# A change to a kernel

A Trainium2 kernel in raw Bass. Each change is traced through the code before it is run; then its result is given, and at the end why.

## The inputs

From the reference program:

~~~python
D_MODEL = 1024
BATCH = 1
SEQ = 256
DEPTH = 2
BLOCK = 128
EPS = 1e-6
ROPE_BASE = 10000.0
MLA_HEADS = 8
MLA_NOPE = 64
MLA_ROPE = 32
MLA_V = 64
MLA_Q_RANK = 384
MLA_KV_RANK = 256
SB_HEADS = 8
SB_DIM = 64
RET_HEADS = 8
RET_DK = 64
RET_DV = 64
BRANCH_WIDTH = 512
N_BRANCH = 3
D_FF = 4 * D_MODEL
IN_SIZES = (MLA_Q_RANK, MLA_KV_RANK, MLA_ROPE,
            SB_HEADS * SB_DIM, SB_HEADS * SB_DIM, SB_HEADS * SB_DIM,
            RET_HEADS * RET_DK, RET_HEADS * RET_DK, RET_HEADS * RET_DV, RET_HEADS * RET_DV,
            N_BRANCH * D_MODEL)
D_IN = sum(IN_SIZES)
HEAD_DIM = 64
GROUP_W = D_MODEL // 4
MIX_W = 4 * GROUP_W
DIFF_HEADS = GROUP_W // HEAD_DIM
DIFF_QK_DIM = HEAD_DIM // 2
CONV_W = GROUP_W
CONV_KERNEL = 31
GMLP_HEADS = GROUP_W // HEAD_DIM
GMLP_W = GROUP_W
CHUNK = 128
FOX_HEADS = GROUP_W // HEAD_DIM
FOX_W = GROUP_W
D_FF_2 = ((8 * D_MODEL // 3 + 127) // 128) * 128
Q_BLOCK = 128
N_MOD = 9
NEG_INF = -1e30
DIFF_Q0 = 0
GMLP0 = CONV0 + 2 * CONV_W
def setup_inputs(seed=0):
    out = dict(first_inputs(seed))
    for name, value in second_inputs(seed + 1).items():
        if name != "x":
            out[name + "_2"] = value
    return out
def setup_inputs(seed=0):
    import zlib
    import numpy as np
    out = dict(_drawn_inputs(seed))
    spreads = {}
    factors = {'mla_q_norm_g': 8.0,
     'mla_kv_norm_g': 8.0,
     'ret_norm_g': 7.299,
     'final_norm_g': 2.767,
     'diff_qk_g_2': 8.0,
     'diff_lambda_2': 8.0,
     'diff_out_g_2': 7.388,
     'conv_b_2': 8.0,
     'conv_norm_g_2': 7.107,
     'conv_norm_b_2': 35.542,
     'gmlp_norm_g_2': 8.0,
     'gmlp_norm_b_2': 40.193,
     'gmlp_bs_2': 3.734,
     'fox_qk_g_2': 8.0,
     'fox_fb_2': 33.44}
    for name, (base, spread) in spreads.items():
        noise = np.random.default_rng([zlib.crc32(name.encode()), seed]).standard_normal(out[name].shape)
        drawn = base * np.exp(spread * noise) if base else spread * noise
        out[name] = __import__('jax').numpy.asarray(drawn.astype(out[name].dtype))
    for name, factor in factors.items():
        out[name] = (out[name] * factor).astype(out[name].dtype)
    return out
~~~

## The kernel

This version passes the check below. Parts that the changes do not touch are left out, as marked.

~~~python
import collections
import math
import numpy as np
import concourse.bass as bass
from concourse import mybir
F32 = mybir.dt.float32
F32R = mybir.dt.float32r
I32 = mybir.dt.int32
ACT = mybir.ActivationFunctionType
ALU = mybir.AluOpType
AX = mybir.AxisListType
P = 128
T = 256
D = 1024
KT = D // P
LAYERS = 2
EPS = 1e-6
CH = 2048
SPLIT = 1024
# ... lines 20 to 24 left out
MOD = 9 * D // P
ADA_Q = 4
ADA_W = 9 * D // ADA_Q
# ... lines 28 to 61 left out
for _j in range(FF_TILES):
    GROUPS1 = GROUPS1 + [(f"up{_j}", "A")]
    if _j % 4 == 0 and _j > 0:
        GROUPS1 = GROUPS1 + [(f"ada{_j // 4 - 1}", "V")]
# ... lines 66 to 81 left out
PIECES_OUT = ((0, 0), (1, 0), (0, 1), (1, 1))
# ... lines 83 to 91 left out
class Plan(Stage):
    def __init__(self, kind, l, chunks, groups, prev=None, x_before=0):
# ... lines 94 to 100 left out
        self.split = [n for n, k in chunks if k == "r"]
        self.split_index = {n: i for i, n in enumerate(self.split)}
        self.raw_before = [prev.raw_before[s] + prev.uses[s] if prev else 0 for s in range(RAW)]
        self.split_before = prev.split_before + len(prev.split) if prev else 0
        names = [n for n, _ in groups]
        self.counted = [n for n in self.split if n not in names and n not in CLOSES and n not in SUMS]
        self.split_at = {}
        for i, name in enumerate(self.split):
            if i < 2:
                continue
            event = before = self.split[i - 2]
# ... lines 112 to 125 left out
        self.counts.update({"act_freed": count["A"], "vec_freed": count["V"], "high_a": len(self.split), "high_b": len(self.split)})
# ... lines 127 to 131 left out
ENDS = {
    "setup": {"rstd_ready": 2, "xn_ready": 4},
    1: {"a_mla": 8, "a_ret": 8, "a_sb": 8, "comb_ready": 4, "cos_done": 6, "cqn_ready": 5, "csq_ready": 3, "down_used": 17,
         "gate_ready": 12, "hH_ready": 16, "h_ready": 16, "key_rope_ready": 1, "latent_rstd": 1, "mix_high": 4, "mix_low": 4,
         "mla_exp": 16, "mla_masked": 8, "mla_p": 16, "mla_rope_ready": 1, "mla_top": 8, "pv_done": 24, "rg_exp": 2,
         "rg_log": 2, "rope_ready": 4, "rot_read": 4, "rstd_ready": 4, "sb_l": 8, "sb_ln": 8, "sb_summed": 8, "sb_w": 8,
         "sb_z": 8, "scored": 24, "softplus_done": 14, "sum_ready": 4, "turned": 8, "uH_ready": 16, "uL_ready": 16,
# ... lines 139 to 141 left out
    2: {"a_copied": 8, "conv_diag": 2, "conv_exp": 2, "conv_log": 1, "conv_normed": 2, "conv_rstd": 1, "conv_sq": 1,
         "conv_step": 46, "do_full": 1, "do_read": 1, "down_used": 23, "fgate_exp": 22, "fgate_log": 22, "fox_l": 1,
         "fox_lf": 1, "gelu_act": 4, "gelu_vec": 6, "gv_ready": 2, "hH_ready": 24, "h_ready": 24, "lam_exp": 1, "lam_sum": 1,
         "ln_rstd": 1, "ln_stat": 1, "mix_high": 4, "mix_low": 4, "o_ready": 6, "o_sq": 2, "p_ready": 8, "pad_zero": 1,
         "pv_done": 8, "row_copied": 6, "row_full": 6, "rstd_ready": 6, "scored": 12, "soft_exp": 24, "softplus_done": 26,
# ... lines 147 to 150 left out
PLANS1, PLANS2 = [], []
for _l in range(LAYERS):
    PLANS1.append(Plan(1, _l, CHUNKS1, GROUPS1, PLANS1[-1] if PLANS1 else None))
for _l in range(LAYERS):
    PLANS2.append(Plan(2, _l, CHUNKS2, GROUPS2, PLANS2[-1] if PLANS2 else PLANS1[-1], 4))
_reached = collections.Counter()
for _stage in [SETUP] + PLANS1 + [FINAL] + PLANS2:
    _stage.base = dict(_reached)
    _reached.update(_stage.ends())
CONST = {}
_at = 0
for _n, _w in (("ident", P), ("ones", P), ("mean64", P), ("mean32", P), ("tri_ge", P), ("tri_le", P), ("rot_mla", P), ("rot_ret", P),
               ("neg_nat", 3 * P), ("neg_tr", 3 * P), ("strict", 3 * P), ("decay", 8 * T), ("freq", 4), ("lam_init", 4), ("select", 48)):
    CONST[_n] = (_at, _w)
    _at += _w
NC = _at
VEC1 = {"mix": (0, 8), "cq": (8, 3), "ckv": (11, 2), "ret": (13, 4), "mlp": (17, 8)}
NV1 = 25
VEC2 = {}
_at = 0
for _n, _w in (("norm", 24), ("ada_b", MOD), ("dqk", 2), ("dout", 1), ("conv_w", 62), ("conv_b", 2), ("cng", 2), ("cnb", 2), ("fqk", 2)):
    VEC2[_n] = (_at, _w)
    _at += _w
NV2 = _at
ROW2 = {"gng": (0, 256), "gnb": (256, 256), "bs": (512, 512), "fb": (1024, 8), "lam": (1032, 128), "wsT": (1160, 512)}
NR2 = 1672
SIGNALS = (
    "y_high", "y_low", "angle_ready", "trig_ready", "temp_act", "temp_vec", "cond_exp", "cond_ready", "ada_last", "row_full", "row_copied", "modx_ready",
    "a_copied", "a_mla", "a_ret", "a_sb", "act_step", "comb_ready", "conv_done", "conv_exp", "conv_normed",
# ... lines 180 to 186 stand in the diff
    "y_copied", "y_ready", "yrstd_ready", "ysq_ready", "z_ready", "z_rstd", "z_sq", "xn_ready", "x_added",
)
class Machine:
    def __init__(self, nc):
        self.nc = nc
        self.now = SETUP
        def sb(name, cols, dt=F32):
            return nc.alloc_sbuf_tensor(name, [P, cols], dt)
        self.raw = sb("raw_weights", RAW * CH)
        self.wH = sb("weights_high", 2 * CH, F32R)
        self.wL = sb("weights_low", 2 * CH, F32R)
        self.x = sb("x", 2 * D)
        self.gain_row = sb("gain_row", D)
        self.mask_r = sb("mask_rounded", 5 * P, F32R)
        self.fox_r = sb("fox_rounded", 16, F32R)
        self.hH = sb("h_high", KT * T, F32R)
        self.hL = sb("h_low", KT * T, F32R)
        self.uH = sb("hidden_high", 2 * 512, F32R)
        self.uL = sb("hidden_low", 2 * 512, F32R)
        self.scratch = sb("scratch", 3072)
        self.work = sb("work", 18432)
        self.consts = sb("consts", NC)
        self.trig = sb("trig", 4 * T)
        self.vec1 = sb("vec1", 2 * NV1)
        self.vec2 = sb("vec2", 2 * NV2)
        self.mods = sb("mods", 2 * MOD)
        self.modx = sb("modx", 2 * 40)
# ... lines 214 to 220 stand in the diff
        self.rows_full = nc.alloc_semaphore("rows_full")
        self.stored = nc.alloc_semaphore("stored")
        self.bank_full = [self.sem(f"bank_full{b}") for b in range(4)]
        self.freed = {"A": self.sem("act_freed"), "V": self.sem("vec_freed"), "X": self.sem("x_ready")}
        self.x_ready = self.freed["X"]
        self.named = {}
        for name in SIGNALS:
            self.named[name] = self.sem(name)
    def sem(self, name):
        return self.nc.alloc_semaphore(name)
    def __getitem__(self, name):
        return self.named[name]
    def enter(self, stage):
        self.now = stage
    def at(self, name, n):
        return self.now.at(name, n)
    def raw_slot(self, plan, name):
        s = plan.index[name] % RAW
        return self.raw[:, s * CH:(s + 1) * CH]
    def halves(self, plan, name):
        b = (plan.split_before + plan.split_index[name]) % 2
        return self.wH[:, b * CH:(b + 1) * CH], self.wL[:, b * CH:(b + 1) * CH]
# ... lines 243 to 250 left out
    def wait_raw(self, eng, plan, name):
        s, n = self.turn(plan, name)
        eng.wait_ge(self.raw_full[s], n * 16)
# ... lines 254 to 256 left out
    def wait_split_first(self, eng, plan, name):
        s, n = self.turn(plan, name)
        eng.wait_ge(self.raw_done[s], n * 2 + 1)
    def wait_full(self, eng, plan, name):
        g = plan.group[name]
        eng.wait_ge(self.bank_full[g % 4], plan.at(f"bank_full{g % 4}", g // 4 + 1))
# ... lines 263 to 277 left out
        elif name in CLOSES:
            self.wait_full(eng, plan, CLOSES[name])
        elif name in SUMS:
# ... lines 281 to 283 left out
def split_high(act, m, plan, i):
    name = plan.split[i]
    raw, (high, _) = m.raw_slot(plan, name), m.halves(plan, name)
    m.wait_raw(act, plan, name)
    if i >= 2:
        m.wait_consumed(act, plan, plan.split[i - 2])
    elif plan.prev is not None:
        m.wait_consumed(act, plan.prev, plan.prev.split[i - 2])
    act.activation(high[:, 0:SPLIT], raw[:, 0:SPLIT], ACT.Copy).then_inc(m["high_a"], 1)
    act.activation(high[:, SPLIT:CH], raw[:, SPLIT:CH], ACT.Copy).then_inc(m["high_b"], 1)
def split_high_half(act, m, plan, i, half):
    name = plan.split[i]
    raw, (high, _) = m.raw_slot(plan, name), m.halves(plan, name)
    if half == 0:
        m.wait_raw(act, plan, name)
        if i >= 2:
            m.wait_consumed(act, plan, plan.split[i - 2])
    c = slice(half * SPLIT, half * SPLIT + SPLIT)
    act.activation(high[:, c], raw[:, c], ACT.Copy).then_inc(m[("high_a", "high_b")[half]], 1)
def split_low_half(dve, m, plan, i, half):
    name = plan.split[i]
    raw, (high, low) = m.raw_slot(plan, name), m.halves(plan, name)
    signal = ("high_a", "high_b")[half]
    c = slice(half * SPLIT, half * SPLIT + SPLIT)
# ... lines 308 to 312 left out
def at_event(split, eng, m, plan, name):
    for i in plan.split_at.get(name, ()):
        split(eng, m, plan, i)
# ... lines 316 to 324 left out
def piece(m, tt, half):
    return slice(tt * D + half * 512, tt * D + half * 512 + 512)
def stat(m, tt, k):
    return m.small[:, 119 + 4 * tt + k:120 + 4 * tt + k]
def softplus(act, m, step, to, z):
    step(act.activation(to, z, ACT.Abs))
    step(act.activation(to, to, ACT.Exp, scale=-1.0))
    act.activation(to, to, ACT.Ln, bias=1.0).then_inc(m["softplus_done"], 1)
def log_sigmoid(dve, m, to, z, n):
    dve.wait_ge(m["softplus_done"], m.at("softplus_done", n))
    return dve.scalar_tensor_tensor(to, z, 0.0, to, ALU.min, ALU.subtract)
def norm_square(act, m, step, s, order, i, power=-0.5):
    tt, half = order[i]
    first = tt not in [t for t, _ in order[:i]]
    c = piece(m, tt, half)
    if s is not None:
        act.wait_ge(m.x_ready, m.at("x_ready", 4 * s + i + 1))
    step(act.activation(h_temp(m)[:, c], m.x[:, c], ACT.Square, accum_out=stat(m, tt, 0 if first else 1)))
    if first:
        step(act.activation(stat(m, tt, 2), stat(m, tt, 0), ACT.Identity, bias=m.small[:, 0:1], scale=1.0 / D))
    else:
        step(act.activation(stat(m, tt, 3), stat(m, tt, 1), ACT.Ln, bias=stat(m, tt, 2), scale=1.0 / D))
        act.activation(stat(m, tt, 3), stat(m, tt, 3), ACT.Exp, scale=power).then_inc(m["rstd_ready"], 1)
# ... lines 348 to 352 left out
def pe_norm(pe, m, plan, s, name, mods=None):
    for tt in range(2):
        for b in range(4):
# ... lines 356 to 359 left out
            for t in (2 * b, 2 * b + 1):
                at = (t % 2) * T + tt * P
                mm = pe.transpose(m.bank(plan, f"{name}_{b}")[:, at:at + P], h_temp(m)[:, tt * D + t * P:tt * D + t * P + P],
# ... lines 363 to 367 left out
def pe_turn_x(pe, m, plan, half, tt, first, n):
    pe.wait_ge(m.x_ready, plan.at("x_ready", PIECES_OUT.index((tt, half)) + 1))
    for t in range(first, first + n):
# ... lines 371 to 374 left out
        mm = pe.transpose(m.bank(plan, name)[:, at:at + P], m.x[:, tt * D + t * P:tt * D + t * P + P], m.const("ident"))
        if tt == 1 and t % 2 == 1:
            mm.then_inc(m.bank_full[plan.group[name] % 4], 1)
def norm_high(act, m, plan, k, name, gain, shift=None):
    def high(t):
# ... lines 380 to 384 left out
        act.activation(m.hH[:, c], modulated(m, t), ACT.Copy).then_inc(m["hH_ready"], 1)
# ... lines 386 to 392 left out
    for b in range(2):
        for t in (2 * b, 2 * b + 1):
            act.activation(modulated(m, t), bank(t), ACT.Identity, bias=shift(t), scale=gain(t)).then_inc(m["temp_act"], 1)
# ... lines 396 to 399 left out
def high_plain(act, m, plan, name, t, gain):
    m.wait_full(act, plan, f"{name}_{t // 2}")
    z = m.bank(plan, f"{name}_{t // 2}")[:, (t % 2) * T:(t % 2 + 1) * T]
    act.activation(m.hH[:, t * T:(t + 1) * T], z, ACT.Copy, scale=gain).then_inc(m["hH_ready"], 1)
# ... lines 404 to 412 left out
def norm_low(dve, m, plan, k, name, gain, shift, weights=None):
# ... lines 414 to 448 left out
def pe_tile(pe, m, plan, name, ft, part):
# ... lines 450 to 452 left out
    wH, wL = m.halves(plan, name)
# ... lines 454 to 456 left out
    for kt in range(4 * part, 4 * part + 4):
# ... lines 458 to 462 left out
def pe_pair(pe, m, plan, name, h_wait=None, between=None):
    pe_begin(pe, m, plan, name)
    wH, wL = m.halves(plan, name)
# ... lines 466 to 480 left out
def pe_tokens(pe, m, plan, name, parts=range(2)):
    wH, wL = m.halves(plan, name)
# ... lines 483 to 496 left out
def pe_down(pe, m, plan, name, j, steps, count):
    wH, wL = m.halves(plan, name)
    def part(tt, half, kt):
        c = slice(kt * D + half * 512, kt * D + half * 512 + 512)
# ... lines 501 to 511 left out
        for kt in range(2):
# ... lines 513 to 517 left out
def hidden_high(act, m, plan, down, j):
# ... lines 519 to 521 left out
    act.activation(m.uH[:, c], hidden(m, j), ACT.Copy).then_inc(m["uH_ready"], 1)
# ... lines 523 to 557 left out
def branch_high(act, m, n):
    for g in range(2):
        act.activation(y_high(m, n, 2 * g, 2), branch_in(m, 4 * n + 2 * g, 2), ACT.Copy).then_inc(m["y_high"], 1)
# ... lines 561 to 573 left out
def ada_acc(m, q):
    return m.work[:, (q % 2) * ADA_W:(q % 2 + 1) * ADA_W]
ADA_SLOTS = 4
def ada_slot(m, i):
    at = (2 * ADA_W, 3 * ADA_W, 10752, 10752 + ADA_W)[i % ADA_SLOTS] if i >= 2 else 6144 + i * ADA_W
    return m.work[:, at:at + ADA_W]
# ... lines 580 to 609 left out
def pe_scores(pe, m, first):
    tasks = (first, first + 1)
# ... lines 612 to 614 left out
    for late in range(2):
# ... lines 616 to 634 left out
        if first >= MLA:
# ... lines 636 to 663 left out
def pe_values(pe, m, first):
    pair, tasks = first // 2, (first, first + 1)
# ... lines 666 to 670 left out
    v = ret_v(m) if first < SB else sb_v(m) if first < MLA else mla_v(m)
# ... lines 672 to 680 left out
def pe_layer1(pe, m, plan):
# ... lines 682 to 684 left out
    if l == 0:
        pe.wait_ge(m.loaded[1], 16)
# ... lines 687 to 704 left out
    for g in range(3):
        name = f"uq{g}"
        pe_begin(pe, m, plan, name)
        for i in range(2):
# ... lines 709 to 711 left out
            w = m.raw_slot(plan, f"uq{n}")
# ... lines 713 to 717 left out
    w = m.raw_slot(plan, "ukv")
# ... lines 719 to 734 left out
        for kt in range(2):
# ... lines 736 to 749 left out
    def branch(n, j, order):
# ... lines 751 to 754 left out
        wH, wL = m.halves(plan, chunk)
# ... lines 756 to 817 left out
def pe_out(pe, m, plan, chunk, group, n, order, between=None):
    half, part = n % 2, n // 2
    name = f"{chunk}{n}"
    wH, wL = m.halves(plan, name)
# ... lines 822 to 847 left out
def mixer_high(act, m, n):
    act.wait_ge(m["o_ready"], m.at("o_ready", 2 * n + 2)) if n < 3 else act.wait_ge(m["y_copied"], m.at("y_copied", 4))
    act.activation(mix_part(m, n)[0], mixed(m, 2 * MIX_ORDER[n], 2), ACT.Copy).then_inc(m["mix_high"], 1)
# ... lines 851 to 854 left out
def pe_mix(pe, m, plan, n, kt, pieces=range(4)):
    name = f"mc{n}"
    wH, wL = m.halves(plan, name)
# ... lines 858 to 866 left out
    for i in pieces:
        tt, half = PIECES_DOWN[i]
        at = kt * T + tt * P
        c = slice(kt * D + half * 512, kt * D + half * 512 + 512)
# ... lines 871 to 876 left out
def mix_high(act, m, source, pair):
    c = slice(2 * pair * T, (2 * pair + 2) * T)
    act.activation(m.hH[:, c], source(m, 2 * pair, 2), ACT.Copy).then_inc(m["mix_high"], 1)
# ... lines 880 to 883 left out
def ada_sums(pe, m, out, q, half):
    blocks = ada_acc(m, q).rearrange("p (b g c) -> p b g c", g=4, c=32)
# ... lines 886 to 888 left out
                       stop=(half == 1), skip_group_check=True)
    return mm
def pe_mod(pe, m, plan, q):
    name = f"ada{q}"
    pe_begin(pe, m, plan, name)
    pe.wait_ge(m["mac_done"], 32 * plan.l + 8 * q + 8)
    ada_sums(pe, m, m.bank(plan, name), q, 0)
    ada_sums(pe, m, m.bank(plan, name), q, 1).then_inc(m.bank_full[plan.group[name] % 4], 1)
def pe_mod_last(pe, m, plan, part):
    if part == 0:
        pe.wait_ge(m["mac_done"], 32 * plan.l + 32)
        pe.wait_ge(m.x_ready, plan.at("x_ready", 5))
    mm = ada_sums(pe, m, m.ps[4], 3, part)
    if part == 1:
        mm.then_inc(m["ada_last"], 1)
def act_layer1(act, m, plan, step, ada):
    l = plan.l
    A = m.freed["A"]
    def full(name):
        m.wait_full(act, plan, name)
        if name in plan.split_index:
            at_event(split_high, act, m, plan, name)
# ... lines 911 to 923 stand in the diff
    for name, t, n in (("cq01", 0, 2), ("cq2kv0", 2, 2), ("kv1pe", 4, 1)):
        full(name)
        act.activation(latent_sq(m, t, n), m.bank(plan, name)[:, 0:n * T], ACT.Square).then_inc(m["csq_ready"], 1)
        act.activation(latent(m, t, 2), m.bank(plan, name)[:, :], ACT.Copy).then_inc(A, 1)
    for g, name in enumerate(("rq0", "rq1", "rk0", "rk1")):
        full(name)
        act.activation(ret_qk(m, 2 * g, 2), m.bank(plan, name)[:, :], ACT.Copy).then_inc(A, 1)
        if l == 0 and g == 1:
            act_angles(act, m)
    full("nc")
    b = m.bank(plan, "nc")
    step(act.activation(m.rs[:, 0:T], b[:, 0:T], ACT.Ln, bias=m.small[:, 0:1], scale=1.0 / 384))
    act.activation(m.rs[:, T:2 * T], b[:, T:2 * T], ACT.Ln, bias=m.small[:, 0:1], scale=1.0 / 256).then_inc(A, 1)
    m.wait_freed(act, plan, "nc")
    act.activation(m.rs[:, :], m.rs[:, :], ACT.Exp, scale=-0.5).then_inc(m["latent_rstd"], 1)
    for g, name in enumerate(("bq0", "bq1", "bk0", "bk1")):
        full(name)
        act.activation(sb_qk(m, 2 * g, 2), m.bank(plan, name)[:, :], ACT.Copy).then_inc(A, 1)
    for g, t in enumerate((ROTATED, 0, 2)):
        name = f"uq{g}"
        m.wait_full(act, plan, name)
        if g == 0:
            act.activation(mla_q(m, t, 2), m.bank(plan, name)[:, :], ACT.Copy).then_inc(A, 1)
        else:
            act.activation(mla_q(m, t), m.bank(plan, name)[:, 0:T], ACT.Copy).then_inc(m.raw_done[plan.index[f"uq{g - 1}"] % RAW], 2)
            act.activation(mla_q(m, t + 1), m.bank(plan, name)[:, T:2 * T], ACT.Copy).then_inc(A, 1)
    for name in ("uq1", "uq2"):
        at_event(split_high, act, m, plan, name)
    for name, v, g in (("bv0", sb_v, 0), ("bv1", sb_v, 1), ("rv0", ret_v, 0), ("rv1", ret_v, 1)):
        full(name)
        act.activation(tiles(v(m), 2)[:, :, g * T:(g + 1) * T], tiles(m.bank(plan, name)[:, :], 2), ACT.Copy).then_inc(A, 1)
# ... lines 955 to 957 left out
    for g in range(2):
        act.wait_ge(m["rg_log"], m.at("rg_log", g + 1))
        act.activation(gates(m, 2 * g, 2), gates(m, 2 * g, 2), ACT.Exp).then_inc(m["rg_exp"], 1)
    def exps(s):
        act.wait_ge(m["mla_top"], m.at("mla_top", s - MLA + 1))
        k, z = 8 + 8 * (s % 2), z_buf(m, s)
        act.activation(z[:, 0:128], z[:, 0:128], ACT.Exp, bias=m.small[:, k + 2:k + 3], scale=MLA_SCALE,
                       accum_out=m.small[:, k + 4:k + 5]).then_inc(m["mla_exp"], 1)
        act.activation(z[:, 128:384], z[:, 128:384], ACT.Exp, bias=m.small[:, k + 3:k + 4], scale=MLA_SCALE,
                       accum_out=m.small[:, k + 5:k + 6]).then_inc(m["mla_exp"], 1)
    for s in range(TASKS + 2):
        if SB <= s < MLA:
# ... lines 970 to 972 left out
            act.activation(z_buf(m, s), score_bank(m, s), ACT.Copy, scale=SB_SCALE).then_inc(m["sb_z"], 1)
# ... lines 974 to 977 left out
            step(act.activation(l_buf(m), l_buf(m), ACT.Exp, scale=-1.0))
            act.activation(l_buf(m), l_buf(m), ACT.Ln, bias=1.0).then_inc(m["sb_l"], 1)
        paired = MLA <= s < TASKS and s % 2 == 0
        if paired:
            gate = f"g{s // 2 - 1}"
            m.wait_full(act, plan, gate)
            split_high_half(act, m, plan, plan.split_at[gate][0], 0)
# ... lines 985 to 992 left out
        elif MLA < s <= TASKS:
            act.wait_ge(m["turned"], m.at("turned", s - MLA))
            act.wait_ge(m["pv_done"], m.at("pv_done", s - 3))
            act.activation(a_buf(m, s - 1), m.ps[6][:, 0:384], ACT.Copy).then_inc(m["a_mla"], 1)
        if paired:
            split_high_half(act, m, plan, plan.split_at[gate][0], 1)
            exps(s + 1)
        if s >= 3 and s % 2 == 1:
            m.wait_freed(act, plan, f"g{s // 2 - 1}")
            act.activation(gates(m, s - 3, 2), gates(m, s - 3, 2), ACT.Exp).then_inc(m["gate_ready"], 1)
        if s >= 3 and s % 2 == 1:
# ... lines 1004 to 1006 left out
            act.activation(branch_in(m, tile), m.ps[7][:, (pair % 2) * T:(pair % 2 + 1) * T], ACT.Copy).then_inc(m["y_copied"], 1)
# ... lines 1008 to 1023 left out
    def after(name, chunk):
        m.wait_full(act, plan, name)
        at_event(split_high, act, m, plan, chunk)
    after("b1_1", "br10")
    after("b1_3", "br11")
    for g in range(2):
        m.wait_full(act, plan, f"yv{g}")
        r = m.scratch[:, 1024 + g * 512:1536 + g * 512]
        act.activation(r, m.bank(plan, f"yv{g}")[:, :], ACT.Ln, bias=m.small[:, 0:1]).then_inc(A, 1)
        m.wait_freed(act, plan, f"yv{g}")
        act.activation(r, r, ACT.Exp, scale=-0.5).then_inc(m["yrstd_ready"], 1)
    act.wait_ge(m["y_ready"], m.at("y_ready", 2))
    branch_high(act, m, 2)
    ada_load(0)
    after("b0_1", "br00")
    after("b0_3", "br01")
    after("b2_1", "br20")
    for j in range(4):
        act.wait_ge(m["comb_ready"], m.at("comb_ready", j + 1))
        mix_high(act, m, comb, j)
        if j == 1:
            after("b2_3", "br21")
    act.wait_ge(m["mix_low"], m.at("mix_low", 4))
    ada_load(1)
    at_event(split_high, act, m, plan, "wc0")
    at_event(split_high, act, m, plan, "wc1")
    at_event(split_high, act, m, plan, "wc2")
    for t in range(KT):
# ... lines 1052 to 1059 stand in the diff
        if not last:
            at_event(split_high, act, m, plan, f"up{j}")
        act.activation(relu_temp(m, j), m.bank(plan, f"up{j}")[:, :], ACT.Relu).then_inc(A, 1)
        m.wait_freed(act, plan, f"up{j}")
        if j >= 2:
            act.wait_ge(m["uL_ready"], m.at("uL_ready", j - 1))
        act.activation(hidden(m, j), relu_temp(m, j), ACT.Square).then_inc(m["u_ready"], 1)
        if 0 < j < FF_TILES - 1:
            at_event(split_high, act, m, plan, f"dn{j - 1}")
        act.wait_ge(m["u_ready"], m.at("u_ready", j + 1))
        hidden_high(act, m, plan, "dn", j)
        if last:
            at_event(split_high, act, m, plan, f"up{j}")
# ... lines 1073 to 1078 stand in the diff
def vec_layer1(dve, m, plan, step):
    l = plan.l
    V = m.freed["V"]
    def g1(name, t=0):
        at = l * NV1 + VEC1[name][0] + t
        return m.vec1[:, at:at + 1]
    split_low_half(dve, m, plan, 0, 0)
    if l == 0:
        dve.wait_ge(m.loaded[2], 16)
    norm_low(dve, m, plan, 0, "n1", lambda t: g1("mix", t), None, 0)
    split_low(dve, m, plan, 1)
    if l > 0:
        vec_mods_last(dve, m, plan.prev, step)
    def full(name):
        m.wait_full(dve, plan, name)
        if name in plan.split_index:
            at_event(split_low, dve, m, plan, name)
    for i, name in enumerate(("cq01", "cq2kv0", "kv1pe", "rq0", "rq1", "rk0", "rk1")):
        full(name)
        if l == 0 and i < 4:
            vec_angles(dve, m, step, i)
    dve.wait_ge(m["latent_rstd"], m.at("latent_rstd", 1))
# ... lines 1101 to 1149 left out
    dve.tensor_tensor(mla_q(m, ROTATED, 2), mla_q(m, ROTATED, 2), t1, ALU.add).then_inc(m["mla_rope_ready"], 1)
    at_event(split_low, dve, m, plan, "uq1")
    for tt in range(2):
        full(f"kv{tt}")
        for i in range(2):
            ins = dve.tensor_copy(mla_v(m)[:, tt * 512 + i * T:tt * 512 + (i + 1) * T],
                                  m.bank(plan, f"kv{tt}")[:, i * T:(i + 1) * T])
            if i == 1:
                ins.then_inc(V, 1)
            elif tt == 1:
                ins.then_inc(m.raw_done[plan.index["ukv"] % RAW], 2)
    at_event(split_low, dve, m, plan, "uq2")
    for name in ("bv0", "bv1", "rv0", "rv1"):
        full(name)
    for g in range(2):
        full(f"rg{g}")
        log_sigmoid(dve, m, gates(m, 2 * g, 2), m.bank(plan, f"rg{g}")[:, :], g + 1).then_inc(m["rg_log"], 1)
    for g in range(2):
        dve.wait_ge(m["rg_exp"], m.at("rg_exp", g + 1))
        dve.tensor_tensor(ret_gate(m, 2 * g, 2), m.bank(plan, f"rg{g}")[:, :], gates(m, 2 * g, 2), ALU.mult).then_inc(V, 1)
    def mac(i):
# ... lines 1171 to 1182 stand in the diff
    def log_weights(i):
        dve.wait_ge(m["sb_summed"], m.at("sb_summed", i - SB + 1))
        step(dve.tensor_tensor(z_buf(m, i), z_buf(m, i), m.ps[6][:, 0:384], ALU.add))
        dve.scalar_tensor_tensor(z_buf(m, i), z_buf(m, i), 0.0, m.const("neg_tr"), ALU.min, ALU.add).then_inc(m["sb_w"], 1)
    def latent_top(s):
        i, z = s - MLA, z_buf(m, s)
        k = 8 + 8 * (s % 2)
        dve.wait_ge(m["scored"], m.at("scored", s + 1))
        if i >= 2:
            dve.wait_ge(m["turned"], m.at("turned", i - 1))
        elif i == 0:
            dve.wait_ge(m["a_sb"], m.at("a_sb", HEADS - 1))
        else:
            dve.wait_ge(m["a_sb"], m.at("a_sb", HEADS))
        dve.tensor_tensor(z, score_bank(m, s), m.const("neg_nat"), ALU.add).then_inc(m["mla_masked"], 1)
        dve.wait_ge(m["mla_masked"], m.at("mla_masked", i + 1))
        dve.tensor_reduce(m.small[:, k:k + 1], z[:, 0:128], AX.X, ALU.max, negate=True)
        step(dve.tensor_reduce(m.small[:, k + 1:k + 2], z[:, 128:384], AX.X, ALU.max, negate=True))
        dve.tensor_scalar(m.small[:, k + 2:k + 4], m.small[:, k:k + 2], MLA_SCALE, None, ALU.mult).then_inc(m["mla_top"], 1)
    def latent_weights(s):
        i, z = s - MLA, z_buf(m, s)
        k = 8 + 8 * (s % 2)
        dve.wait_ge(m["mla_exp"], m.at("mla_exp", 2 * i + 2))
        step(dve.reciprocal(m.small[:, k + 6:k + 8], m.small[:, k + 4:k + 6]))
        dve.tensor_scalar(z[:, 0:128], z[:, 0:128], m.small[:, k + 6:k + 7], None, ALU.mult).then_inc(m["mla_p"], 1)
# ... lines 1208 to 1265 left out
    dve.wait_ge(m["gate_ready"], m.at("gate_ready", 12))
# ... lines 1267 to 1298 left out
    def add_out(i):
        m.wait_full(dve, plan, f"wo{i}")
        c = piece(m, *PIECES_OUT[i])
# ... lines 1302 to 1314 left out
    def mods(q):
        name = f"ada{q}"
# ... lines 1317 to 1442 left out
FOX = 8
FILL2 = {0: ("gv",), 1: ("cx1",), 2: ("fq",), 3: ("fk", "sfq", "cm"), 4: ("ff",), 5: ("sfk", "cv", "gu"), 6: ("gs0", "gs1")}
MIX_ORDER = (1, 2, 0, 3)
DIFF_SCALE = 32 ** -0.5
# ... lines 1447 to 1465 left out
def act_row(act, m, plan, r):
    for half in range(2):
        act.wait_ge(m["row_full"], m.at("row_full", 2 * r + half + 1))
        act.activation(gate_row(m, r)[:, half * 512:half * 512 + 512], row_bank(m, plan, r, half)[:, :],
                       ACT.Copy).then_inc(m["row_copied"], 1)
def pe_layer2(pe, m, plan):
# ... lines 1472 to 1489 left out
    def fill(name):
# ... lines 1491 to 1493 left out
        elif name in plan.split_index and name != "ff":
            pe_pair(pe, m, plan, name)
        elif name == "ff":
            pe_begin(pe, m, plan, name)
            m.wait_split(pe, plan, name)
            wH, wL = m.halves(plan, name)
# ... lines 1500 to 1508 left out
        elif name in ("cx0", "cx1"):
# ... lines 1510 to 1518 left out
        elif name in ("gs0", "gs1"):
# ... lines 1520 to 1546 left out
    def scores(first):
        tasks = (first, first + 1)
        if first >= 2:
            pe.wait_ge(m["soft_exp"], m.at("soft_exp", 2 * first))
# ... lines 1551 to 1558 left out
        def add(to, lhsT, rhs, stop=False):
# ... lines 1560 to 1569 left out
        if first >= FOX:
# ... lines 1571 to 1583 left out
    def values(first):
        pair, heads = first // 2, (first, first + 1)
        if pair >= 1:
            pe.wait_ge(m["y_copied"], m.at("y_copied", pair))
        pe.wait_ge(m["a_copied"], m.at("a_copied", first + 2))
        if first == 4:
            m.wait_freed(pe, plan, "fv")
            pe.wait_ge(m["do_read"], m.at("do_read", 1))
        v = diff_v(m) if first < 4 else fox_v(m)
# ... lines 1593 to 1662 left out
def diag(m, r):
    return m.scratch[:, (r % 2) * D:(r % 2 + 1) * D]
def gate_row(m, r):
    return m.gain_row[:, :] if r == 1 else m.work[:, 1672:1672 + D]
def mod_col(m, k, t):
    return mod(m, m.now.l, 8 * k + t)
def act_layer2(act, m, plan, step, row2):
    l = plan.l
    A = m.freed["A"]
    def full(name):
        m.wait_full(act, plan, name)
        at_event(split_high, act, m, plan, name)
    def norm(k, name):
        norm_high(act, m, plan, k, name, lambda t: modx(m, l)[:, 8 * k + t:8 * k + t + 1], lambda t: mod_col(m, 3 * k, t))
    def ffn(n, before):
        for j in range(FF2_TILES):
# ... lines 1679 to 1686 left out
            act.wait_ge(m["fgate_log"], m.at("fgate_log", before + j + 1))
# ... lines 1688 to 1690 left out
            if 0 < j < FF2_TILES - 1:
                at_event(split_high, act, m, plan, f"fd{n}_{j - 1}")
            hidden_high(act, m, plan, f"fd{n}_", j)
            if j == FF2_TILES - 1:
                at_event(split_high, act, m, plan, f"fd{n}_{j - 1}")
    def head_scale(name, k):
# ... lines 1697 to 1699 left out
        act.activation(head_rs(m, k), head_rs(m, k), ACT.Exp, scale=-0.5).then_inc(m["z_rstd"], 1)
    def head_values(name, k, to):
        full(name)
        act.activation(head_sq(m, k), m.bank(plan, name)[:, :], ACT.Square).then_inc(m["z_sq"], 1)
        act.activation(to, m.bank(plan, name)[:, :], ACT.Copy).then_inc(A, 1)
# ... lines 1705 to 1715 left out
    def extras(s):
        if s == 1:
            m.wait_full(act, plan, "gv")
            act.activation(gmlp_v(m), m.bank(plan, "gv")[:, :], ACT.Copy).then_inc(A, 1)
            gelu_square("gv", 0, gmlp_v(m))
            at_event(split_high, act, m, plan, "gv")
        elif s == 2:
            gelu_softplus(0)
        elif s == 3:
# ... lines 1725 to 1728 left out
            act.activation(fox_qk(m, 2, 2), m.bank(plan, "fk")[:, :], ACT.Copy).then_inc(A, 1)
# ... lines 1730 to 1732 left out
            act.activation(cols(m, STAT + 16, 2), cols(m, STAT + 16, 2), ACT.Exp, scale=-0.5).then_inc(m["ln_rstd"], 1)
            m.wait_freed(act, plan, "cm")
            act.activation(head_sq(m, 1), conv_acc(m, 0, 2), ACT.Square).then_inc(m["conv_sq"], 1)
        elif s == 5:
            head_scale("sfk", 3)
            full("cv")
            act.activation(temp(m)[:, 0:T], m.bank(plan, "cv")[:, 0:T], ACT.Ln, bias=m.small[:, 0:1], scale=1.0 / 256).then_inc(A, 1)
            m.wait_freed(act, plan, "cv")
            act.activation(temp(m)[:, 0:T], temp(m)[:, 0:T], ACT.Exp, scale=-0.5).then_inc(m["conv_rstd"], 1)
            at_event(split_high, act, m, plan, "ff")
            m.wait_freed(act, plan, "ff")
            step(act.activation(cols(m, FOX_L, 8), cols(m, FOX_Y, 8), ACT.Abs))
            step(act.activation(cols(m, FOX_L, 8), cols(m, FOX_L, 8), ACT.Exp, scale=-1.0))
# ... lines 1746 to 1748 left out
        elif s == 6:
            act.wait_ge(m["conv_log"], m.at("conv_log", 1))
            act.activation(conv_gate(m), conv_gate(m), ACT.Exp).then_inc(m["conv_exp"], 1)
            m.wait_full(act, plan, "gu")
            act.activation(gmlp_u(m), m.bank(plan, "gu")[:, :], ACT.Copy).then_inc(A, 1)
            gelu_square("gu", 1, gmlp_u(m))
            mixer_high(act, m, 0)
            at_event(split_high, act, m, plan, "gu")
        elif s == 7:
            gelu_softplus(1)
        elif s == 8:
            gelu_exp(1)
            at_event(split_high, act, m, plan, "fv")
        elif s == 9:
            mixer_high(act, m, 1)
        elif s == 10:
# ... lines 1765 to 1767 left out
            act.activation(head_rs(m, 0), head_rs(m, 0), ACT.Exp, scale=-0.5).then_inc(m["z_rstd"], 1)
            mixer_high(act, m, 2)
            at_event(split_high, act, m, plan, "mc0")
        elif s == 11:
            at_event(split_high, act, m, plan, "mc1")
# ... lines 1773 to 1775 left out
    split_high(act, m, plan, 1)
    ffn(1, 0)
    for i in range(4):
        norm_square(act, m, step, 0, PIECES_DOWN, i)
    act_row(act, m, plan, 1)
    norm(1, "n2")
    at_event(split_high, act, m, plan, f"fd1_{FF2_TILES - 1}")
# ... lines 1783 to 1793 left out
    act.activation(diff_v(m), m.bank(plan, "dv")[:, :], ACT.Copy).then_inc(A, 1)
    head_scale("sdk", 1)
    at_event(split_high, act, m, plan, "dv")
    def exps(i):
# ... lines 1798 to 1804 left out
        scale = DIFF_SCALE if i < FOX else 1.0
        z, b = z_buf(m, i), score_bank(m, i)
        act.activation(z[:, 0:128], b[:, 0:128], ACT.Exp, bias=m.small[:, k + 2:k + 3], scale=scale,
                       accum_out=m.small[:, k + 4:k + 5]).then_inc(m["soft_exp"], 1)
        act.activation(z[:, 128:384], b[:, 128:384], ACT.Exp, bias=m.small[:, k + 3:k + 4], scale=scale,
                       accum_out=m.small[:, k + 5:k + 6]).then_inc(m["soft_exp"], 1)
    for s in range(TASKS2 + 2):
        if s == 8:
            m.wait_full(act, plan, "fv")
            act.activation(fox_v(m), m.bank(plan, "fv")[:, :], ACT.Copy).then_inc(A, 1)
        f = finished(s - 1)
        if f is not None:
# ... lines 1817 to 1819 left out
            act.activation(a_buf(m, f), m.ps[6][:, 0:384], ACT.Copy).then_inc(m["a_copied"], 1)
        if s == 4:
            at_event(split_high, act, m, plan, "fk")
# ... lines 1823 to 1826 left out
        if f is not None and f % 2 == 1:
# ... lines 1828 to 1833 left out
            act.activation(to, m.ps[7][:, (pair % 2) * T:(pair % 2 + 1) * T], ACT.Copy).then_inc(m["y_copied"], 1)
        extras(s)
    mixer_high(act, m, 3)
    at_event(split_high, act, m, plan, "mc2")
    for i in range(4):
        norm_square(act, m, step, 1, PIECES_DOWN, i)
    act_row(act, m, plan, 2)
    norm(2, "n3")
    at_event(split_high, act, m, plan, "mc3")
    ffn(2, FF2_TILES)
    if plan.next is not None:
        split_high(act, m, plan.next, 0)
        for i in range(4):
            norm_square(act, m, step, 2, PIECES_DOWN, i)
def vec_layer2(dve, m, plan, step):
# ... lines 1849 to 1867 left out
    def ffn(n, before):
        for j in range(FF2_TILES):
            e, fg, fu = gate_temp(m, j), f"fg{n}_{j}", f"fu{n}_{j}"
            full(fg)
            log_sigmoid(dve, m, e, m.bank(plan, fg)[:, :], before + j + 1 + (SIGMOIDS2 if before else 0)).then_inc(m["fgate_log"], 1)
# ... lines 1873 to 1911 left out
    def taps(first, n):
        for k in range(PE_TAPS + first, PE_TAPS + first + n):
# ... lines 1914 to 2070 left out
    for s in range(TASKS2 + 2):
# ... lines 2072 to 2082 left out
        elif s == 6:
            split_low_half(dve, m, plan, plan.split_at["ff"][0], 1)
            dve.wait_ge(m["conv_normed"], m.at("conv_normed", 2))
            log_sigmoid(dve, m, conv_gate(m), conv_acc(m, 0, 2), FF2_TILES + 3).then_inc(m["conv_log"], 1)
# ... lines 2087 to 2104 left out
def pool_layer2(pool, m, plan):
    l = plan.l
    def taps(t, first, n):
        at = l * NV2 + VEC2["conv_w"][0] + 31 * t + first
        w = m.vec2[:, at:at + n].unsqueeze(2).to_broadcast([P, n, P])
        pool.tensor_tensor(tiles(conv_diag(m, t, first, n), n), wide(m.const("ident"), n), w, ALU.mult).then_inc(m["conv_diag"], 1)
# ... lines 2111 to 2115 left out
            m.wait_full(pool, plan, name)
            taps(0, 0, 8)
        elif name == "fg1_5":
            m.wait_full(pool, plan, name)
            taps(1, 0, 8)
        elif name == "mo0":
            m.wait_consumed(pool, plan, "mc2")
            diagonal(pool, m, l, 2)
        elif name == "fg2_4" and plan.next is not None:
            m.wait_full(pool, plan, name)
            diagonal(pool, m, l + 1, 0)
        elif name == "n2_0":
            pool.wait_ge(m.rows_full, l * 16 + 16)
            w = tiles(rows(m, "wsT"), 4)
            pool.tensor_tensor(w, w, wide(m.const("tri_le"), 4), ALU.mult).then_inc(m["ws_ready"], 1)
            pool.memset(m.work[:, 3208:3208 + PAD], 0.0)
            pool.memset(m.work[:, 3208 + CW:3208 + CW + PAD], 0.0).then_inc(m["pad_zero"], 1)
TWO_PI = (6.28125, 0.0019350051879882812, 2 * math.pi - 6.28125 - 0.0019350051879882812)
ROUND = 12582912.0
def setup_positions(m):
    return m.work[:, 5 * T:6 * T].bitcast(I32)
def setup_condition(m, n=0):
# ... lines 2138 to 2145 stand in the diff
        for b in m.loaded:
            dve.wait_ge(b, 16)
        step(dve.tensor_copy(pos, setup_positions(m)))
        for k in range(2):
            ins = dve.tensor_scalar(tiles(ang[:, 2 * k * T:(2 * k + 2) * T], 2), wide(pos, 2), m.const("freq")[:, k:k + 1], None, ALU.mult)
        step(ins)
        for k in range(2):
            ins = dve.tensor_scalar(tiles(n, 4)[:, k::2], tiles(ang, 4)[:, k::2], 1.0 / (2 * math.pi), 0.25 - 0.25 * k, ALU.mult, ALU.add)
        step(ins)
    elif part == 1:
        step(dve.tensor_scalar(n, n, ROUND, None, ALU.add))
        step(dve.tensor_scalar(n, n, ROUND, None, ALU.subtract))
        step(dve.scalar_tensor_tensor(ang, n, -TWO_PI[0], ang, ALU.mult, ALU.add))
    elif part == 2:
        step(dve.scalar_tensor_tensor(ang, n, -TWO_PI[1], ang, ALU.mult, ALU.add))
        step(dve.scalar_tensor_tensor(ang, n, -TWO_PI[2], ang, ALU.mult, ALU.add))
        cosines = tiles(ang, 4)[:, 0::2]
        step(dve.tensor_scalar(cosines, cosines, 0.5 * math.pi, None, ALU.add))
        dve.tensor_scalar(ang, ang, 3.1415925, -3.1415925, ALU.min, ALU.max).then_inc(m["angle_ready"], 1)
    else:
        dve.wait_ge(m["cond_exp"], 1)
        c, e = setup_condition(m), setup_condition(m, 1)
        step(dve.tensor_scalar(e, e, 1.0, None, ALU.add))
        step(dve.reciprocal(e, e))
        step(dve.tensor_tensor(m.small[:, 32:40], c, e, ALU.mult))
def act_setup(act, m, step):
    act.preload_act_table_set("natural_log_exp_and_others")
# ... lines 2173 to 2178 stand in the diff
    act.activation(setup_condition(m, 1), setup_condition(m), ACT.Exp, scale=-1.0).then_inc(m["cond_exp"], 1)
    act.wait_ge(m.loaded[6], 16)
    act.activation(m.mask_r[:, 0:P], m.const("ident"), ACT.Copy)
    act.activation(m.mask_r[:, P:2 * P], m.const("neg_nat")[:, 0:P], ACT.Copy)
    for b, name in enumerate(("tri_le", "tri_le", "ones")):
        act.activation(m.mask_r[:, (2 + b) * P:(3 + b) * P], m.const(name), ACT.Copy)
def act_angles(act, m):
    act.preload_act_table(ACT.Sin)
    act.wait_ge(m["angle_ready"], 1)
    act.activation(m.trig[:, :], m.trig[:, :], ACT.Sin).then_inc(m["trig_ready"], 1)
    act.preload_act_table_set("natural_log_exp_and_others")
def act_final(act, m, step):
    for i in range(4):
        norm_square(act, m, step, 0, PIECES_DOWN, i)
def vec_final(dve, m):
    last = PLANS1[-1]
    for tt, half in PIECES_DOWN:
        if half == 0:
            dve.wait_ge(m["rstd_ready"], last.at("rstd_ready", 2 + tt + 1))
        c = piece(m, tt, half)
        dve.scalar_tensor_tensor(m.x[:, c], m.x[:, c], stat(m, tt, 3), m.gain_row[:, half * 512:half * 512 + 512], ALU.mult,
                                 ALU.mult).then_inc(m.x_ready, 1)
    norm_unit(dve, m, 0, 0)
    norm_unit(dve, m, 0, 1)
def build(nc, x, pos, c, consts, vec1, vec2, final, row2, stream1, stream2, ada, out):
    m = Machine(nc)
    with nc.Block() as block:
        @block.sync
        def _(sp):
# ... lines 2208 to 2215 stand in the diff
                for i, (name, _) in enumerate(plan.chunks):
                    if plan is PLANS1[0] and i == 2:
                        sp.dma_start(setup_positions(m), pos).then_inc(m.loaded[3], 16)
                        sp.dma_start(m.consts[:, late:NC], consts[:, late:NC]).then_inc(m.loaded[4], 16)
                        sp.dma_start(setup_condition(m), c).then_inc(m.loaded[5], 16)
                        sp.dma_start(m.consts[:, ident:late], consts[:, ident:late]).then_inc(m.loaded[6], 16)
                        sp.dma_start(m.vec2[:, :], vec2).then_inc(m.loaded[7], 16)
                        sp.dma_start(m.gain_row[:, :], final).then_inc(m.loaded[8], 16)
                    s, k = m.turn(plan, name)
                    sp.wait_ge(m.raw_done[s], k * 2)
                    sp.dma_start(m.raw[:, s * CH:(s + 1) * CH], stream[plan.l * len(plan.chunks) + i]).then_inc(m.raw_full[s], 16)
            for i, (tt, half) in enumerate(PIECES_DOWN):
                col = piece(m, tt, half)
                sp.wait_ge(m.x_ready, PLANS2[-1].at("x_ready", 8 + i + 1))
                sp.dma_start(out[:, col], m.x[:, col]).then_inc(m.stored, 16)
            sp.wait_ge(m.stored, 64)
        @block.scalar
        def _(act):
            step = Steps(act, m["act_step"])
            m.enter(SETUP)
            act_setup(act, m, step)
            for plan in PLANS1:
                m.enter(plan)
                act_layer1(act, m, plan, step, ada)
# ... lines 2240 to 2245 left out
        def _(dve):
# ... lines 2247 to 2249 left out
            for plan in PLANS1:
# ... lines 2251 to 2258 left out
        def _(pool):
            for plan in PLANS1:
# ... lines 2261 to 2266 left out
        def _(pe):
            for plan in PLANS1:
# ... lines 2269 to 2350 left out
def second_chunk(name, a, l):
    w = a["w_in_2"][l]
    at = {"dq": 0, "dk": 256, "dv": 512, "ca": 768, "cg": 1024, "gu": 1280, "gv": 1536, "fq": 1792, "fk": 2048, "fv": 2304, "ff": 2560}
    if name in at:
        return packed(w[:, at[name]:at[name] + 256], 8) if name != "ff" else packed(
            np.concatenate([w[:, 2560:2564], np.zeros((D, 28), np.float32)] * 4 + [np.zeros((D, P), np.float32)], 1), 8)
# ... lines 2357 to 2372 left out
def laid_out(a):
# ... lines 2374 to 2403 left out
    ada = a["ada_w_2"].reshape(LAYERS, KT, P, ADA_Q, ADA_W).transpose(0, 3, 1, 2, 4).reshape(LAYERS * 32, P, ADA_W)
    x = a["x"][0].reshape(2, P, D).transpose(1, 0, 2).reshape(P, 2 * D)
    return {
        "x": x, "pos": np.broadcast_to(a["positions"], (P, T)), "c": feature(a["c_2"][0]), "consts": constants(),
        "vec1": vec1, "vec2": vec2, "final": np.broadcast_to(a["final_norm_g"], (P, D)), "row2": row2, "stream1": stream(PLANS1[0], first_chunk, a),
        "stream2": stream(PLANS2[0], second_chunk, a), "ada": ada,
    }
def kernel(**inputs):
# ... lines 2412 to 2419 left out
    out = nc.dram_tensor("out_x", (P, 2 * D), F32, kind="ExternalOutput").ap()
    build(nc, *args, out)
    got = run_bass_kernel_spmd(nc, [arrays], core_ids=[0]).results[0]["out_x"]
    return np.ascontiguousarray(got.reshape(P, 2, D).transpose(1, 0, 2).reshape(1, T, D))
~~~

## The check

Each version is built for the chip and then run in the instruction-level simulator with its race detector on. The run must end, and the outputs must be finite and agree with the reference within bounds. A version can fail by a data race, a semaphore race, a deadlock, NaN or inf, wrong values, a read of memory that it has not written, or a refusal by the build. The simulator fills memory that was never written with NaN and refuses most reads of bytes that still belong to an earlier tile. The race detector takes semaphore waits and drains, with what follows from them, as order. Queue order serves between TensorE's matmuls and transposes, except in the row-tile case below; on another engine it does not order a compute instruction's write after an earlier compute instruction's read, whatever the distance. It also counts as data races, when nothing orders them, two engines on one PSUM bank and 32-partition quadrant, reads included; two matmuls from different row tiles of one tiling mode into one bank and quadrant; and two Pool instructions in which different Q7 cores both read or both write the same 16 partitions, the cores being counted from each operand's start partition. A wait on an engine's compute instruction covers its earlier compute instructions. Most reads of SBUF or PSUM bytes last written under another tensor's name are refused, padding included.

## Change 1, to the kernel above

~~~diff
--- before.py
+++ after.py
@@ -180,7 +180,7 @@
     "conv_rstd", "conv_sq", "conv_step", "do_full", "do_read", "cos_done", "cqn_ready", "csq_ready", "down_used", "fgate_exp",
     "diag_ready", "conv_diag", "fox_l", "fox_lf", "gelu_act", "gelu_vec", "gv_ready", "hH_ready", "h_ready", "high_a", "high_b",
     "key_rope_ready", "lam_exp", "lam_sum", "latent_rstd", "ln_rstd", "ln_stat", "mac_done", "mix_high", "mix_low",
-    "eps_ready", "softplus_done", "rg_log", "gate_ready", "fgate_log", "conv_log",
+    "eps_ready", "mac_first", "softplus_done", "rg_log", "gate_ready", "fgate_log", "conv_log",
     "mla_exp", "mla_masked", "mla_p", "mla_rope_ready", "mla_top", "mods_ready", "o_ready", "o_sq", "p_ready",
     "pad_zero", "pv_done", "rg_exp", "rope_ready", "rot_read", "rstd_ready", "sb_l", "sb_ln", "sb_summed", "sb_w", "sb_z",
     "scored", "soft_exp", "sum_ready", "top", "turned", "uH_ready", "uL_ready", "u_ready", "vec_step", "ws_ready",
@@ -214,7 +214,7 @@
         self.small = sb("small", 128)
         self.rs = sb("rs", 2 * T)
         self.ps = [nc.alloc_psum_tensor(f"bank{b}", [P, 512], F32) for b in range(8)]
-        self.loaded = [nc.alloc_semaphore(f"input_loaded{i}") for i in range(9)]
+        self.loaded = [nc.alloc_semaphore(f"input_loaded{i}") for i in range(10)]
         self.raw_full = [nc.alloc_semaphore(f"raw_full{s}") for s in range(RAW)]
         self.raw_done = [nc.alloc_semaphore(f"raw_done{s}") for s in range(RAW)]
         self.ada_full = [nc.alloc_semaphore(f"ada_full{s}") for s in range(4)]
@@ -911,13 +911,21 @@
     def ada_load(j):
         for i in (2 * j, 2 * j + 1):
             act.dma_start(ada_slot(m, i), ada[l * 32 + i]).then_inc(m.ada_full[i % 4], 16)
+    def mac_first(q):
+        act.wait_ge(m.ada_full[(8 * q) % 4], l * 128 + 16 * (2 * q) + 16)
+        if q >= 2:
+            m.wait_full(act, plan, f"ada{q - 2}")
+        act.activation(ada_acc(m, q), ada_slot(m, 8 * q), ACT.Copy, scale=m.small[:, 32:33]).then_inc(m["mac_first"], 1)
     def g1(name, t):
         at = l * NV1 + VEC1[name][0] + t
         return m.vec1[:, at:at + 1]
     if l == 0:
-        split_high(act, m, plan, 0)
+        m.wait_raw(act, plan, plan.split[0])
+        split_high_half(act, m, plan, 0, 1)
         act.wait_ge(m.loaded[2], 16)
     norm_high(act, m, plan, 0, "n1", lambda t: g1("mix", t))
+    if l == 0:
+        m.wait_split_first(act, plan, plan.split[0])
     split_high(act, m, plan, 1)
     if l == 0:
         act_condition(act, m)
@@ -1052,8 +1060,6 @@
         if t == 4:
             at_event(split_high, act, m, plan, "wc3")
         high_plain(act, m, plan, "n2", t, g1("mlp", t))
-    for i in range(4):
-        norm_square(act, m, step, 0, PIECES_OUT, i, -1.0)
     for j in range(FF_TILES):
         last = j == FF_TILES - 1
         m.wait_full(act, plan, f"up{j}")
@@ -1073,6 +1079,10 @@
         if j + 2 < FF_TILES:
             act.wait_ge(m["mac_done"], 32 * l + 2 * j + 2)
             ada_load(j + 2)
+        if 2 <= j < 6:
+            norm_square(act, m, step, 0, PIECES_OUT, j - 2, -1.0)
+        if j % 4 == 2 and j < 12:
+            mac_first(j // 4 + 1)
     split_high(act, m, plan.next, 0)
     for i in range(4):
         norm_square(act, m, step, 1, PIECES_DOWN, i)
@@ -1171,12 +1181,13 @@
         q, kt = i // 8, i % 8
         dve.wait_ge(m.ada_full[i % 4], l * 128 + (16 * (i // 4) + 16))
         ck = m.small[:, 32 + kt:33 + kt]
-        if kt == 0:
-            if q >= 2:
-                m.wait_full(dve, plan, f"ada{q - 2}")
-            elif l > 0:
+        if i == 0:
+            if l > 0:
                 dve.wait_ge(m["ada_last"], l)
             dve.tensor_scalar(ada_acc(m, q), ada_slot(m, i), ck, None, ALU.mult).then_inc(m["mac_done"], 1)
+        elif kt == 0:
+            dve.wait_ge(m["mac_first"], 3 * l + q)
+            dve.sem_inc(m["mac_done"], 1)
         else:
             dve.wait_ge(m["mac_done"], 32 * l + i)
             dve.scalar_tensor_tensor(ada_acc(m, q), ada_slot(m, i), ck, ada_acc(m, q), ALU.mult, ALU.add).then_inc(m["mac_done"], 1)
@@ -2138,8 +2149,13 @@
     return m.work[:, 6 * T + 8 * n:6 * T + 8 * n + 8]
 def vec_setup(dve, m):
     dve.memset(m.small[:, 0:1], EPS).then_inc(m["eps_ready"], 1)
+    dve.wait_ge(m.loaded[0], 16)
     norm_unit(dve, m, 0, 0)
+    dve.wait_ge(m.loaded[9], 16)
     norm_unit(dve, m, 0, 1)
+    first, name = PLANS1[0], PLANS1[0].split[0]
+    m.wait_raw(dve, first, name)
+    dve.tensor_copy(m.halves(first, name)[0][:, 0:SPLIT], m.raw_slot(first, name)[:, 0:SPLIT]).then_inc(m["high_a"], 1)
 def vec_angles(dve, m, step, part):
     ang, n, pos = m.trig[:, :], m.work[:, 0:4 * T], m.work[:, 4 * T:5 * T]
     if part == 0:
@@ -2173,6 +2189,8 @@
     act.wait_ge(m.loaded[0], 16)
     act.wait_ge(m["eps_ready"], 1)
     for i in range(4):
+        if i == 2:
+            act.wait_ge(m.loaded[9], 16)
         norm_square(act, m, step, None, PIECES_DOWN, i)
 def act_condition(act, m):
     act.wait_ge(m.loaded[5], 16)
@@ -2208,8 +2226,9 @@
             for s in range(RAW):
                 sp.sem_inc(m.raw_done[s], 2)
             ident, late = P, CONST["freq"][0]
-            sp.dma_start(m.x[:, :], x).then_inc(m.loaded[0], 16)
+            sp.dma_start(m.x[:, 0:D], x[:, 0:D]).then_inc(m.loaded[0], 16)
             sp.dma_start(m.consts[:, 0:ident], consts[:, 0:ident]).then_inc(m.loaded[1], 16)
+            sp.dma_start(m.x[:, D:2 * D], x[:, D:2 * D]).then_inc(m.loaded[9], 16)
             sp.dma_start(m.vec1[:, :], vec1).then_inc(m.loaded[2], 16)
             for plan in PLANS1 + PLANS2:
                 stream = stream1 if plan.kind == 1 else stream2
~~~

### Trace

1. The hunks, in order.
 - Signal list: a new semaphore `mac_first`.
 - `self.loaded`: nine semaphores become ten.
 - `act_layer1` head: new `mac_first(q)`, in which ACT writes `ada_acc(m, q)` from `ada_slot(m, 8 * q)`. For l == 0, ACT splits only half 1 of split 0, and later takes `wait_split_first` before `split_high(..., 1)`.
 - Before the FF loop: four `norm_square` calls are removed.
 - FF loop tail: `norm_square` at j = 2..5, `mac_first` at j = 2, 6, 10.
 - `mac` on DVE: for kt == 0 and q > 0 the multiply becomes a wait and a `sem_inc`.
 - `vec_setup`: waits on `loaded[0]` and `loaded[9]`, and DVE writes half 0 of the first high weights.
 - `act_setup`: a wait on `loaded[9]` at i == 2.
 - SP: the x load is cut into columns 0:1024 and 1024:2048.

2. Can x be read before it lands? `x[:, 0:D]` raises `loaded[0]` and `x[:, D:2 * D]` raises `loaded[9]`, each by 16 and each used once. ACT waits for `loaded[0]`, then for `loaded[9]` at i == 2. The definition of `PIECES_DOWN` is left out, but `vec_final` takes the rstd of row tile tt when `half == 0`, and that pairs with a row-tile-major order, so i = 0, 1 read columns 0:1024. On DVE `norm_unit(..., 0)` follows `loaded[0]` and `norm_unit(..., 1)` follows `loaded[9]`. `for b in m.loaded` takes in the tenth at 16, which it reaches. Separate semaphores mean that no partial DMA count is mixed.

3. First split. DVE runs `m.wait_raw(dve, first, name)` and copies raw 0:1024 into `halves(...)[0]` 0:1024, an F32R tensor in SBUF; ACT waits for the same raw and runs half 1 on 1024:2048. The regions are disjoint. The operand is an fp32 SBUF copy on VectorE, legal in both memories. Rounding may differ from ACT's, but the low half is taken against whatever the high tile holds, judging by `raw, (high, low)` in `split_low_half`.

4. Is `high_a` now incremented by two engines out of order? DVE makes increment 1; ACT's `split_high(..., 1)` makes increment 2. Without order a wait for 1 could be met by either. ACT takes `wait_split_first`, which is `raw_done[s] >= n * 2 + 1`. SP starts `raw_done` at 2; turn 1 has n = 1 (since `wait_raw` asks for `n * 16`), so the wait is for 3. That third count comes from the low split of half 0, which `split_low_half(dve, m, plan, 0, 0)` runs after its `high_a` wait; its increment line is left out, but SP's refill test `k * 2` needs two counts per turn. DVE's copy thus precedes ACT's second `high_a` increment. `high_b` stays ACT's alone.

5. Does that wait hang? ACT issues half 1 before anything that depends on DVE's layer 1. DVE finishes `vec_setup` with rstd from ACT setup and the raw DMA, then starts layer 1 with the half 0 low split, before `norm_low`. PE's transposes need the normalised x, which DVE wrote in setup. Besides the `vec1` load (`loaded[2]`), ACT's `norm_high` needs only those. The third count arrives without ACT having passed the wait. No cycle.

6. `mac_first` indices. FF_TILES is 4096 / 256 = 16. The branch fires at j = 2, 6, 10 with q = 1, 2, 3. At j = 2 `ada_load(4)` has just loaded i = 8, 9; at j = 6, i = 16, 17; at j = 10, i = 24, 25. So slot 8q is issued just ahead. The awaited count is `l * 128 + 32q + 16`: for l = 0, q = 1 that is 48, the third fill of slot 0 (i = 0, 4, 8). For l = 1, q = 3 it is 128 + 112 = 240, the fifteenth fill. Both are exact. ADA_W is 2304; the slot is work 4608:6912 and the accumulator is 2304:4608 for odd q, 0:2304 for q = 2: no overlap.

7. Is the accumulator free? q = 1: ACT has waited for `mac_done >= 32 * l + 6`, so DVE has passed i = 0 with its `ada_last` wait for l > 0; PE's last read of the preceding layer's q = 3 is therefore ordered. q = 2: ACT waits for `ada0`, which GROUPS1 places after up4, while ACT has already met up6; PE's read is over. q = 3: `ada1` follows up8, and j = 10 is later. DVE's earlier accumulations into these buffers were complete for PE to have summed them. The work region at j = 2 held earlier mixer data; ACT's wait for `mix_low` 4 and three FF tiles come before, but the earlier layout is left out.

8. Handover and slot reuse. DVE waits for `mac_first >= 3 * l + q`: 1, 2, 3, then 4, 5, 6, matching three increments per layer. Then `sem_inc` supplies the count that the multiply gave, so mac(8q + 1)'s wait for `32 * l + i` still totals. The next fill of slot 0, i = 8q + 4, is issued at j = 4q after `mac_done >= 32l + 8q + 2`, which includes that `sem_inc`, hence ACT's read. `m.small[:, 32:33]` was written in DVE setup of the condition, before mac(0); the `mac_done` waits cover it. Copy with an SBUF column as scale is the form `high_plain` uses.

9. Can `sem_inc` overtake mac(8q - 1)? The Trainium skill's PSUM page says a sequencer increment is no completion signal, so this matters: PE waits for 8q in `pe_mod`, ACT for 8q at j = 4q - 1. `mac_first(q)` itself guarantees only 8q - 2. Further order: at j = 4q ACT runs `split_high` for event up{j} after passing its 8q wait at j = 4q - 1, and DVE's low split of that event, or its work on the hidden tile, needs ACT's result from j = 4q. If DVE does either before mac(8q), mac(8q - 1) was complete when the increment fires. The place of `mac` in DVE's FF loop is left out, so this is a remaining risk and not a demonstrated fault.

10. The moved `norm_square`. `PIECES_OUT` yields rstd at i = 2 and 3, now j = 4 and 5. Power -1.0 gives the squared-relu scale, applied to token rows after the down projection. The down add of x counts as `x_ready` 5 to 8; a DVE wait on the rstd there comes after all tiles, and it also orders x reads before x writes. A wait for both placed before tile 4 would hang, yet nothing printed places one there. `x_ready` 1 to 4 hold before n2's last transposes, so no new cycle appears.

11. Its junk output goes to `h_temp`, whose address is left out. In the loop the live regions are 0:4608, 4608:9216 and 10752:15360 of work, besides relu and hidden temporaries. The former place already coexisted with loads into 6144:15360. Work extends to 18432, so 3072 columns lie clear of the ada buffers and could hold the 2048; the printed lines show no overlap. Tables: Square, Ln, Exp and Relu serve already in these stages.

12. Weighing. No certain fault follows. The riskiest new access is the two-engine use of `high_a`, closed by `wait_split_first`; next is the `sem_inc` of `mac_done`, closed if DVE meets ACT's j = 4q work first; then the `h_temp` write during the FF loop. The forecast is that the version passes, with a semaphore race or data race as the likely alternatives.

Verdict before the run: it passes the check (chance of passing: 70 in 100).

### Result

The version failed with a semaphore race.

~~~text
SemaphoreRace: DVE (I-5182) increments semaphore 177:mac_done from 8 to 9 and is not ordered after Activation (I-1372)'s wait for it >= 8, which can be met by DVE (I-5167) (incremented it to 8) and also by this update: on hardware the wait may pass after either.
~~~

## Trying a fix

Step 9 found this: DVE's `sem_inc` for i = 8 raises `mac_done` from 8 to 9 without waiting for mac(7), whose increment to 8 ACT awaits at j = 3. The repair must order every such increment after mac(8q - 1), so DVE waits for `32 * l + i`.

~~~diff
--- before.py
+++ after.py
@@ -1188,4 +1188,5 @@
         elif kt == 0:
             dve.wait_ge(m["mac_first"], 3 * l + q)
+            dve.wait_ge(m["mac_done"], 32 * l + i)
             dve.sem_inc(m["mac_done"], 1)
         else:
~~~

The new wait is met only when mac(i - 1) has completed, so the increment comes after every count awaited by ACT or PE up to `32 * l + i`. This holds for q = 1, 2, 3 in both layers. No count changes, and `mac_first` needs at most 8q - 2, so no cycle arises. A data race hidden so far is the main risk, likely through `h_temp` in the FF loop or the earlier accumulator write at j = 2, whose older layout is left out. Chance of passing: 80 in 100.

The patched version passed the check.

The pass confirms that waiting for `32 * l + i` before the `sem_inc` removes the race, and neither feared data race was reported; the patched version was not run on a chip. It cures the fault and gives up no part of the change. No extra order reaches the next multiply, since `mac(8q + 1)` already waits for `32 * l + 8q + 1`, a total that needs `mac(8q - 1)` as well. The try's "must" is stricter than the rule: an increment ordered after ACT's and PE's waits for 8q would also have been safe. The moved `norm_square` and the split load were not tested alone.

## Why change 1 failed

An increment that a wait did not count, and that can meet it in place of one it counted, is safe only if it is ordered after that wait, or after the increments that the wait counted. Before the change the increment to 8q + 1 rode on `tensor_scalar`, behind the preceding multiply in a strict FIFO engine.

Taken at its word, the race could harm a chip (not run). An early count lets ACT's `ada_load(5)` overwrite slot 3 under `mac(7)`.

The trace in hindsight. Step 9 asked the deciding question, "Can `sem_inc` overtake mac(8q - 1)?", and recounted the floor of 8q - 2 correctly. It then made the answer depend on DVE doing, before `mac(8q)`, work whose place is left out: "DVE's low split of that event, or its work on the hidden tile, needs ACT's result from j = 4q". The message shows that no such order held before the increment.

DVE's FF loop is left out, so the printed code could not settle the order, but its waits supported a firmer warning. The one wait that the change adds before `sem_inc` is met by an increment that ACT issues at j = 2, ahead of its competing wait at j = 3. Step 8 had called the count sound ("still totals"), checking the sum but not which increments can meet each value. Step 7's conclusion for q = 2 and 3 also stands on ACT's own waits for `mac_done`, at j = 6 and 10. Step 12 then said "No certain fault follows" and set a semaphore race below a pass.

The `ada_full` counts and slot ranges of step 6 hold. The `h_temp` risk of step 11 is unchanged in the patched version, which the check accepted.

To carry over. When an engine instruction's semaphore increment is replaced by a standalone `sem_inc`, list every wait on the counts around it. For each wait that does not count the `sem_inc` and that it could meet in place of a counted increment, require that the `sem_inc` be ordered after that wait or after the increments that the wait counted. Its place in the queue behind the previous engine instruction does not give that order.
